# A change to a kernel

A Trainium2 kernel in Tile. Each change is traced through the code before it is run; then its result is given, and at the end why.

## The inputs

From the reference program:

~~~python
D_MODEL = 1024
BATCH = 1
SEQ = 256
DEPTH = 1
CTX_LEN = 256
GRID_W = 64
N_HEADS = 8
HEAD_DIM = 64
D_ATTN = N_HEADS * 2 * HEAD_DIM
D_HYENA = D_MODEL
SHORT_CONV = 3
FILTER_EMB = 33
FILTER_ORDER = 64
DECAY_TARGET = 1e-2
FAST_DECAY_PCT = 0.3
SLOW_DECAY_PCT = 1.5
D_FF = 2816
ROPE_THETA = 10000.0
Q_BLOCK = 128
N_MOD = 9
N_PROJ = 3 * D_HYENA + 3 * D_ATTN + 2 * D_MODEL
SPLITS = (3 * D_HYENA, 3 * D_HYENA + D_ATTN, 3 * D_HYENA + 2 * D_ATTN, 3 * D_HYENA + 3 * D_ATTN)
EPS = 1e-6
kernel_name = 'hybrid_hyena_diffattn_macaron_dit_layer'
_drawn_inputs = setup_inputs
def setup_inputs(seed: int = 0) -> dict:
    key = jax.random.key(seed)
    ks = jax.random.split(key, 32)
    f32 = jnp.float32
    def nrm(k, shape, scale):
        return jax.random.normal(k, shape, f32) * scale
    return {
        'x': nrm(ks[0], (BATCH, SEQ, D_MODEL), 1.0),
        'c': nrm(ks[1], (BATCH, D_MODEL), 1.0),
        'ctx': nrm(ks[2], (BATCH, CTX_LEN, D_MODEL), 1.0),
        'c_ctx': nrm(ks[3], (D_MODEL,), 1.0),
        'w_ada': nrm(ks[4], (DEPTH, D_MODEL, N_MOD * D_MODEL), 0.5 * D_MODEL ** -0.5),
        'b_ada': nrm(ks[5], (DEPTH, N_MOD * D_MODEL), 0.01),
        'norm_g': 1.0 + nrm(ks[6], (DEPTH, 6, D_MODEL), 0.02),
        'w_ff_in': nrm(ks[7], (DEPTH, 2, D_MODEL, 2 * D_FF), D_MODEL ** -0.5),
        'w_ff_out': nrm(ks[8], (DEPTH, 2, D_FF, D_MODEL), D_FF ** -0.5),
        'w_in': nrm(ks[9], (DEPTH, D_MODEL, N_PROJ), D_MODEL ** -0.5),
        'hy_conv_w': nrm(ks[10], (DEPTH, SHORT_CONV, 3 * D_HYENA), SHORT_CONV ** -0.5),
        'hy_conv_b': nrm(ks[11], (DEPTH, 3 * D_HYENA), 0.01),
        'filt_w1': nrm(ks[12], (DEPTH, FILTER_EMB, FILTER_ORDER), FILTER_EMB ** -0.5),
        'filt_b1': nrm(ks[13], (DEPTH, FILTER_ORDER), 0.1),
        'filt_w2': nrm(ks[14], (DEPTH, FILTER_ORDER, FILTER_ORDER), FILTER_ORDER ** -0.5),
        'filt_b2': nrm(ks[15], (DEPTH, FILTER_ORDER), 0.1),
        'filt_w3': nrm(ks[16], (DEPTH, FILTER_ORDER, FILTER_ORDER), FILTER_ORDER ** -0.5),
        'filt_b3': nrm(ks[17], (DEPTH, FILTER_ORDER), 0.1),
        'filt_w4': nrm(ks[18], (DEPTH, FILTER_ORDER, 2 * D_HYENA), FILTER_ORDER ** -0.5),
        'filt_freq': 1.0 + nrm(ks[19], (DEPTH, FILTER_ORDER), 0.01),
        'hy_bias': nrm(ks[20], (DEPTH, D_HYENA), 0.1),
        'lambda_q1': nrm(ks[21], (DEPTH, HEAD_DIM), 0.1),
        'lambda_k1': nrm(ks[22], (DEPTH, HEAD_DIM), 0.1),
        'lambda_q2': nrm(ks[23], (DEPTH, HEAD_DIM), 0.1),
        'lambda_k2': nrm(ks[24], (DEPTH, HEAD_DIM), 0.1),
        'subln_g': 1.0 + nrm(ks[25], (DEPTH, 2 * HEAD_DIM), 0.02),
        'w_hy_out': nrm(ks[26], (DEPTH, D_HYENA, D_MODEL), D_HYENA ** -0.5),
        'w_da_out': nrm(ks[27], (DEPTH, D_ATTN, D_MODEL), D_ATTN ** -0.5),
        'w_o': nrm(ks[28], (DEPTH, D_MODEL, D_MODEL), D_MODEL ** -0.5),
    }
def setup_inputs(seed=0):
    import zlib
    import numpy as np
    out = dict(_drawn_inputs(seed))
    spreads = {}
    factors = {'b_ada': 3.279,
     'norm_g': 5.021,
     'hy_conv_b': 8.0,
     'filt_b1': 7.565,
     'filt_b2': 7.394,
     'filt_b3': 5.297,
     'filt_freq': 8.0,
     'lambda_q1': 8.0,
     'lambda_k1': 8.0,
     'lambda_q2': 3.217,
     'subln_g': 8.0}
    for name, (base, spread) in spreads.items():
        noise = np.random.default_rng([zlib.crc32(name.encode()), seed]).standard_normal(out[name].shape)
        drawn = base * np.exp(spread * noise) if base else spread * noise
        out[name] = jnp.asarray(drawn.astype(out[name].dtype))
    for name, factor in factors.items():
        out[name] = (out[name] * factor).astype(out[name].dtype)
    return out
~~~

## The kernel

This version passes the check below. Parts that the changes do not touch are left out, as marked.

~~~python
import math
from contextlib import ExitStack
import numpy as np
import concourse.bass as bass
import concourse.tile as tile
from concourse import mybir
from concourse._compat import with_exitstack
F32 = mybir.dt.float32
F32R = mybir.dt.float32r
I32 = mybir.dt.int32
AF = mybir.ActivationFunctionType
ALU = mybir.AluOpType
AX = mybir.AxisListType
P = 128
D = 1024
KT = D // P
SEQ = 256
CTX = 256
T2 = SEQ + CTX
DFF = 2816
FT = DFF // P
NH = 8
EPS = 1e-6
GROUPS1 = [(0, 7), (7, 14), (14, 22)]
NE, NE2 = 3, 5
MAGIC = 12582912.0
# ... lines 27 to 29 left out
PI_BELOW = 3.1415925
NRAW, NG, NT = 4, 34, 13
WARM, WARM2, WARM3, WARM4 = 9, 2, 5, 5
NF, NF1 = 4, 2
ADA = [([0] * 3 + [2, 2, 1, 2], [1] * 8), ([3] * 5 + [4] * 2, [1] * 8), ([1] * 8, [0] * 8), ([1] * 2 + [0] * 6, [0] * 8)]
V_C, V_CC, V_NG, V_BA, V_CW, V_CB, V_HB, V_SG = 0, 8, 16, 64, 136, 208, 232, 240
V_LQ1, V_LK1, V_LQ2, V_LK2, V_FB, V_FF, V_MASK = 241, 242, 243, 244, 245, 248, 249
NV = 250
class InOrder:
    pin = True
    def __init__(self, tc, engine, always=False):
        self.tc, self.engine, self.always = tc, engine, always
    def __getattr__(self, name):
        op = getattr(self.engine, name)
        def issue(*args, **kwargs):
            r = op(*args, **kwargs)
            return self.tc.keep_in_program_order(r) if InOrder.pin or self.always else r
        return issue
@with_exitstack
def tile_layer(ctx: ExitStack, tc: tile.TileContext, A: dict, out: bass.AP):
    nc = tc.nc
    PSUM = bass.MemoryType.PSUM
    act, dve, pe = (InOrder(tc, e) for e in (nc.scalar, nc.vector, nc.tensor))
    dve_late, act_late = InOrder(tc, nc.vector, True), InOrder(tc, nc.scalar, True)
    const = ctx.enter_context(tc.tile_pool(name="const", bufs=1))
    wp = ctx.enter_context(tc.tile_pool(name="wp", bufs=3))
    gp = ctx.enter_context(tc.tile_pool(name="gp", bufs=1))
    pp = ctx.enter_context(tc.tile_pool(name="pp", bufs=8, space=PSUM))
    dram = ctx.enter_context(tc.tile_pool(name="dram", bufs=1, space=bass.MemoryType.DRAM))
    def ps(name):
        return pp.tile([P, 512], F32, tag="ps", name=name)
    def G(name, dt=F32):
        return gp.tile([P, 512], dt, tag="g", bufs=NG, name=name)
    def T(name, dt=F32):
        return gp.tile([P, 512], dt, tag="t", bufs=NT, name=name)
    def S(name, n, bufs=4):
        return gp.tile([P, n], F32, tag=f"s{n}", bufs=bufs, name=name)
    class Arr:
        def __init__(self, name, n, t, dt=F32):
            self.per, self.t, self.name, self.dt, self.tiles = 512 // t, t, name, dt, {}
        def at(self, k, t0=0, t1=None):
            i, o = k // self.per, (k % self.per) * self.t
            if i not in self.tiles:
                self.tiles[i] = G(self.name, self.dt)
            return self.tiles[i][:, o + t0:o + (self.t if t1 is None else t1)]
    vec = const.tile([P, NV], F32, name="vec")
    ident = const.tile([P, P], F32, name="ident")
    rn = const.tile([P, KT], F32, name="rn")
    sc = const.tile([P, 34], F32, name="sc")
    ch = const.tile([P, KT, 4], F32R, name="ch")
    c4 = const.tile([P, NF, 4], F32, name="c4")
    xs = const.tile([P, KT, SEQ], F32, name="xs")
    hh = const.tile([P, KT, T2], F32R, name="hh")
    hl = const.tile([P, KT, T2], F32R, name="hl")
    ones = const.tile([P, P], F32, name="ones")
    modall = const.tile([P, 2, 72], F32, name="modall")
    modx, modc = modall[:, 0, :], modall[:, 1, :]
    sel = const.tile([4, 2], F32, name="sel")
    lamc = const.tile([P, 2], F32, name="lamc")
    gsall = const.tile([P, 2, KT], F32, name="gsall")
    ssum = const.tile([P, 2 * NH], F32, name="ssum")
    ssq = const.tile([P, 184], F32, name="ssq")
    mhalf = const.tile([P, 8], F32, name="mhalf")
    rowdram = dram.tile([2, KT, P], F32, name="rowdram")
    kdram = dram.tile([P, 2, 4, 512], F32, name="kdram")
    cs = Arr("cs", KT, CTX)
    def flat(w):
        return w.rearrange("p k n -> p (k n)")
    plan = [("early", q, i) for q in range(4) for i in range(2)]
    for gi, (f0, f1) in enumerate(GROUPS1):
        for r in range(2 if gi == 2 else 1):
            plan.extend(("wi1", c, g) for c in range(max(f0, NE), f1) for g in range(2))
            plan.extend(("wo1", d, gi) for d in range(KT))
# ... lines 103 to 106 left out
    for h in range(NH):
        heads.append(("win", 24 + h))
        heads.append(("win", 32 + h))
        if h < 4:
            for d in (2 * h, 2 * h + 1):
                heads += [("win", 48 + d), ("whyo", d)]
        else:
            heads.append(("win", 56 + h - 4))
    for d in range(4, 8):
        heads += [("win", 56 + d), ("wdao", 0, d - 4)]
# ... lines 117 to 125 left out
    def source(u):
        if u[0] in ("early", "early2"):
            c0, c1 = ((0, 2), (2, NE))[u[2]]
            return A["wi1" if u[0] == "early" else "wi2"][c0:c1, :, :, 2 * u[1]:2 * u[1] + 2].rearrange("c g p k n -> p (c g) (k n)")
        if u[0] in ("wi1", "wi2"):
            return A[u[0]][u[1], u[2]]
# ... lines 132 to 141 left out
    held = [("wot", 1, 2), ("wot", 1, 3), ("wo2", 0, FT - 2), ("wo2", 1, FT - 2)]
    wt = []
    raws, ready, at = [], [], [0]
    def prefetch(upto, raw_upto):
        while len(raws) < min(raw_upto, len(plan)):
            src = source(plan[len(raws)])
            raw = wp.tile([P, 1024], F32, tag="raw", bufs=NRAW, name="raw")
            n = src.shape[1] * src.shape[2]
            nc.sync.dma_start(raw[:, :n].rearrange("p (k n) -> p k n", k=src.shape[1]), src)
            raws.append((raw, n))
        while len(ready) < min(upto, len(plan)):
            raw, n = raws[len(ready)]
            pool, bufs = (wt[0], 2) if plan[len(ready)] in held else (wp, 3)
            wh = pool.tile([P, 1024], F32R, tag="wh", bufs=bufs, name="wh")
            wl = pool.tile([P, 1024], F32R, tag="wl", bufs=bufs, name="wl")
            split(raw[:, :n], wh[:, :n], wl[:, :n])
            ready.append((wh, wl))
    def W(*u, ahead=3):
        i = at[0]
        assert plan[i] == u, (plan[i], u)
        at[0] += 1
        prefetch(i + ahead, i + 3)
        w, ready[i], raws[i] = ready[i], None, None
        return w
    side = []
    def pump(n=1):
        for _ in range(n):
            for g in list(side):
                try:
                    next(g)
                except StopIteration:
                    side.remove(g)
    def drain():
        while side:
            pump()
    def split(src, hi, lo):
        act.activation(hi, src, AF.Copy)
        dve.tensor_tensor(lo, src, hi.bitcast(F32), ALU.subtract)
    def mm3(o, ah, al, bh, bl, start, stop):
        pe.matmul(o, lhsT=ah, rhs=bh, start=start, stop=False)
        pe.matmul(o, lhsT=ah, rhs=bl, start=False, stop=False)
        pe.matmul(o, lhsT=al, rhs=bh, start=False, stop=stop)
    def quarter(q, outs, w, n, j0=0):
        for lo in range(2):
            for k in range(2):
                kk = 2 * q + k
                for j, o in enumerate(outs, j0):
                    c = slice((2 * j + k) * P, (2 * j + k + 1) * P)
                    if lo:
                        pe.matmul(o, lhsT=w[0][:, c], rhs=hl[:, kk, 0:n], start=False, stop=kk == KT - 1)
                    else:
                        pe.matmul(o, lhsT=w[0][:, c], rhs=hh[:, kk, 0:n], start=kk == 0, stop=False)
                        pe.matmul(o, lhsT=w[1][:, c], rhs=hh[:, kk, 0:n], start=False, stop=False)
    def project_pairs(o, w, pairs):
        n = len(pairs)
        for k in range(n):
            c = slice(k * P, (k + 1) * P)
            t = pairs[k].shape[1] // 2
            if k < n - 1:
                pe.matmul(o, lhsT=w[0][:, c], rhs=pairs[k], start=k == 0, stop=False)
            pe.matmul(o[:, :t], lhsT=w[1][:, c], rhs=pairs[k][:, :t], start=False, stop=False)
            if k == n - 1:
                pe.matmul(o, lhsT=w[0][:, c], rhs=pairs[k], start=False, stop=True)
    def both(o, dst):
        t = o.shape[1] // 2
        lo = T("half")[:, :t]
        act.activation(lo, o[:, t:], AF.Copy)
        dve.tensor_tensor(dst, o[:, :t], lo, ALU.add)
        return dst
    def project(o, w, moving, k0=0, k1=None):
        wh, wl = w
        n = len(moving)
        for k in range(k0, n if k1 is None else k1):
            bh, bl = moving[k]
            mm3(o, wh[:, k * P:(k + 1) * P], wl[:, k * P:(k + 1) * P], bh, bl, k == 0, k == n - 1)
    def tokens(t0, t1):
        return [(hh[:, k, t0:t1], hl[:, k, t0:t1]) for k in range(KT)]
    def arrs(ah, al):
        return [(ah.at(k), al.at(k)) for k in range(KT)]
    def rsqrt_cols(y, s, n, inv):
        m = S("rs_m", 8, 6)[:, :n]
        dve.tensor_scalar(m, s, inv, EPS, ALU.mult, ALU.add)
        nc.gpsimd.tensor_tensor(y, m, mhalf[:, 0:n], ALU.pow)
    def rsqrt_tok(s0, s1, early):
        inv = 1.0 / D
        if early:
            m0 = S("rt_m", 1, 10)
            dve.tensor_scalar(m0, s0, inv, EPS, ALU.mult, ALU.add)
            return m0
        m, y = s0, S("rt_y", 1, 10)
        dve.scalar_tensor_tensor(m, s1, inv, m, ALU.mult, ALU.add)
        nc.gpsimd.tensor_tensor(y, m, mhalf[:, 0:1], ALU.pow)
        return y
    def tok_sums(acc, t):
        st = ps("st")
        for i in range(t // P):
            pe.matmul(st[:, i:i + 1], lhsT=acc[:, i * P:(i + 1) * P], rhs=ones[:, 0:1], start=True, stop=True)
        return st[:, :t // P]
    def tok_bcast(y, n):
        bc = ps("bc")
        for i in range(n):
            pe.matmul(bc[:, i * P:(i + 1) * P], lhsT=y[:, i:i + 1].to_broadcast([P, P]), rhs=ident,
                             start=True, stop=True)
        return bc[:, :n * P]
    def rstd(acc, t):
        y = S("rs_y", 4, 6)[:, :t // P]
        rsqrt_cols(y, tok_sums(acc, t), t // P, 1.0 / D)
        return y
    def sumsq(acc, src, k, t):
        if k == 0:
            act.activation(acc, src, AF.Square)
        else:
            sq = T("sq")[:, :t]
            act.activation(sq, src, AF.Square)
            dve.tensor_tensor(acc, acc, sq, ALU.add)
    def modulated(src, rb, gs, sh, k, t0, t1):
        m = T("mod")[:, :t1 - t0]
        dve.tensor_tensor(m, src, rb, ALU.mult)
        act.activation(m, m, AF.Identity, bias=sh, scale=gs)
        split(m, hh[:, k, t0:t1], hl[:, k, t0:t1])
    def ffn_act(pg, t):
        sg = T("sg")[:, :t]
        act.activation(sg, pg[0], AF.Silu)
        dve.tensor_tensor(sg, sg, pg[1], ALU.mult)
        if t == T2:
            ah, al = G("ah", F32R), G("al", F32R)
        else:
            a = G("a", F32R)
            ah, al = a[:, :t], a[:, t:]
        split(sg, ah, al)
        return ah, al
    def ffn_in(w, c, t0, t1):
        pg = []
        for g in range(2):
            o = ps("ffi")[:, :t1 - t0]
            project(o, W(w, c, g), tokens(t0, t1))
            pg.append(o)
            if g == 0:
                pump()
        a = ffn_act(pg, t1 - t0)
        pump()
        return a
    def cols_pre(mod, norm, chunk, gs, k0=0, k1=KT):
        dve.scalar_tensor_tensor(gs[:, k0:k1], mod[:, (chunk + 1) * 8 + k0:(chunk + 1) * 8 + k1], 1.0,
                                       vec[:, V_NG + 8 * norm + k0:V_NG + 8 * norm + k1], ALU.add, ALU.mult)
        return gs
    def cols_post(mod, norm, chunk, half):
        hg = S("hg", 8, 6)
        dve.scalar_tensor_tensor(hg, mod[:, chunk * 8:(chunk + 1) * 8], half,
                                       vec[:, V_NG + 8 * norm:V_NG + 8 * norm + 8], ALU.mult, ALU.mult)
        return hg
# ... lines 293 to 296 left out
    for i in range(4):
        for k in range(2 * i, 2 * i + 2):
            cs.at(k)
        if i == 1:
            nc.sync.dma_start(ident, A["ident"])
        nc.sync.dma_start(xs[:, 2 * i:2 * i + 2], A["xc"][:, 2 * i:2 * i + 2, 0:SEQ])
        nc.sync.dma_start(cs.tiles[i].rearrange("p (k t) -> p k t", k=2), A["xc"][:, 2 * i:2 * i + 2, SEQ:T2])
    nc.sync.dma_start(sel, A["sel"])
    araw = {}
    def ada_load(q):
        for k in range(KT):
            araw[q, k] = G("araw")
            nc.sync.dma_start(araw[q, k], A["wada01"][q, :, k])
# ... lines 310 to 313 left out
    for r in range(2):
        s = sc[:, 8 * r:8 * r + 8]
        act.activation(ch[:, :, r], s, AF.Copy)
        dve.tensor_tensor(ch[:, :, 2 + r], s, ch[:, :, r].bitcast(F32), ALU.subtract)
        act.activation(c4[:, :, r], s[:, 0:NF], AF.Copy)
    s1 = ExitStack()
    fp = s1.enter_context(tc.tile_pool(name="fp", bufs=1))
    cb2 = [fp.tile([P, D], F32, name=f"cb{r}") for r in range(2)]
    def keep_warm(n):
        o = ps("warm")
        for _ in range(n):
            pe.matmul(o[:, 0:P], lhsT=ones, rhs=ones, start=True, stop=True)
    keep_warm(WARM)
    def fsin(dst, src, i):
        a, kk = T("fa")[0:64, 0:SEQ], T("fk")[0:64, 0:SEQ]
        dve.tensor_scalar(a, src, vec[0:64, V_FB + i:V_FB + i + 1], vec[0:64, V_FF:V_FF + 1], ALU.add, ALU.mult)
        dve.tensor_scalar(kk, a, 1.0 / (2 * math.pi), MAGIC, ALU.mult, ALU.add)
        dve.tensor_scalar(kk, kk, -MAGIC, None, ALU.add)
        for cc in (TWO_PI_1, TWO_PI_2, TWO_PI_3):
            dve.scalar_tensor_tensor(a, kk, -cc, a, ALU.mult, ALU.add)
        dve.tensor_scalar(a, a, PI_BELOW, -PI_BELOW, ALU.min, ALU.max)
        act.activation(dst, a, AF.Sin)
    def butterfly(w, eo, name):
        ev = T("ev")
        act.activation(ev, eo[0], AF.Copy)
        for j in range(2):
            v = T(name)
            if j == 0:
                dve.tensor_tensor(v, ev, eo[1], ALU.add)
            elif w == 0:
                dve.tensor_tensor(v, ev, eo[1], ALU.subtract)
            else:
                dve.tensor_tensor(v, eo[1], ev, ALU.subtract)
            yield 2 * w + j, v
    def filters():
# ... lines 349 to 368 left out
        h3 = T("h3", F32R)[:, 0:SEQ]
        act.activation(h3[0:64, :], hcur, AF.Copy)
        dve.tensor_tensor(h3[64:P, :], hcur, h3[0:64, :].bitcast(F32), ALU.subtract)
        w4 = [(G("w4h", F32R), G("w4l", F32R)) for _ in range(4)]
# ... lines 373 to 381 left out
        for cb in range(2):
            pd = []
            for tt in range(2):
                hf, hb = T("hf"), T("hb")
                for z, dst in ((0, hf), (1, hb)):
                    o = ps("fo")
                    r = slice(tt * P, (tt + 1) * P)
                    pe.matmul(o, lhsT=h3[:, r], rhs=w4[2 * z + cb][0], start=True, stop=False)
                    pe.matmul(o, lhsT=h3[:, r], rhs=w4[2 * z + cb][1], start=False, stop=True)
                    mk = vec[:, V_MASK:V_MASK + 1] if (z == 1 and tt == 0) else 1.0
                    dve.scalar_tensor_tensor(dst, o, mk, decay[2 * tt + cb], ALU.mult, ALU.mult)
                parts = []
                for op in (ALU.add, ALU.subtract):
# ... lines 395 to 397 left out
                    split(v, vh, vl)
                    parts.append((vh, vl))
                pd.append(parts)
                act.activation(hf, hf, AF.Abs)
                act.activation(hb, hb, AF.Abs)
                if tt == 0:
                    ab = T("ab")
                    dve.tensor_tensor(ab, hf, hb, ALU.add)
                else:
                    dve.tensor_tensor(ab, ab, hf, ALU.add)
                    dve.tensor_tensor(ab, ab, hb, ALU.add)
# ... lines 409 to 427 left out
    def bcast_c(r):
        for half in range(2):
            o = ps("cbc")
            for j in range(4):
                k = 8 * r + 4 * half + j
                pe.matmul(o[:, j * P:(j + 1) * P], lhsT=sc[:, k:k + 1].to_broadcast([P, P]), rhs=ident,
                          start=True, stop=True)
            act.activation(cb2[r][:, half * 512:(half + 1) * 512], o, AF.Copy)
    bcast_c(0)
    bcast_c(1)
    keep_warm(WARM2)
    arow, xr = {}, {}
    def ada_row(q):
        n = 4
        row = T("row")
        act.activation(row[0:n, :], arow[q][0:n, :], AF.Copy)
        arow[q] = row[0:n, :]
    def ada_split(q, k0=0):
        for k in range(k0, KT):
            ah, al = G("ah", F32R), G("al", F32R)
            split(araw[q, k], ah, al)
            araw[q, k] = ah, al
    def ada_quarter(q, k0=0):
        if k0 == 0 and q not in arow:
            arow[q] = ps("arow")
        for k in range(k0, KT):
            for i in range(2):
                pe.matmul(arow[q][0:4, :], lhsT=ch[:, k, :], rhs=araw[q, k][i], start=k == 0 and i == 0,
                          stop=k == KT - 1 and i == 1)
    def ada_raw(q, n):
        if q not in arow:
            arow[q] = ps("arow")
        for k in range(n):
            pe.matmul(arow[q][0:4, :], lhsT=c4[:, k, :], rhs=araw[q, k], start=k == 0, stop=False)
    def normed(q, rb):
        for k in (2 * q, 2 * q + 1):
            xr[k] = T("xr")
            dve.tensor_tensor(xr[k][:, 0:SEQ], xs[:, k, :], rb[:, 0:SEQ], ALU.mult)
            dve.tensor_tensor(xr[k][:, SEQ:T2], cs.at(k), rb[:, SEQ:T2], ALU.mult)
    def ada_cols(q):
# ... lines 468 to 480 left out
        for k in (k0, k0 + 1):
            for r in range(2):
                t = slice(r * SEQ, (r + 1) * SEQ)
                sh, gs = modall[:, r, k:k + 1], gsall[:, r, k:k + 1]
                if k == k0 and r == 1:
                    dve.tensor_scalar(hh[:, k, t], xr[k][:, t], gs, sh, ALU.mult, ALU.add)
                else:
                    act.activation(hh[:, k, t], xr[k][:, t], AF.Identity, bias=sh, scale=gs)
            for r in range(2):
# ... lines 490 to 493 left out
    arow[0] = ps("arow")
    pe.matmul(arow[0][0:4, :], lhsT=c4[:, 0, :], rhs=araw[0, 0], start=True, stop=False)
    y = rstd(acc, T2)
    for k in range(1, NF):
        pe.matmul(arow[0][0:4, :], lhsT=c4[:, k, :], rhs=araw[0, k], start=False, stop=False)
    ada_split(0, NF)
    bc = tok_bcast(y, 4)
# ... lines 501 to 505 left out
    rb = T("rb")
    act.activation(rb, bc, AF.Copy)
    ada_cols(0)
    ada_raw(1, NF1)
    pg = [ps("ffi") for _ in range(2 * NE)]
    acts = []
    for q in range(4):
        w = W("early", q, 0, ahead=2)
        if q < 3:
            ada_split(q + 1, NF1 if q == 0 else 0)
        if q < 2:
            ada_load(q + 2)
        n = 4 if q == 0 else 3
        quarter(q, pg[0:n], w, T2)
        w2 = W("early", q, 1, ahead=2)
        if q < 3:
            ada_quarter(q + 1, NF1 if q == 0 else 0)
            ada_row(q + 1)
            normed(q + 1, rb)
        if n == 3:
            quarter(q, pg[3:4], w, T2, 3)
        else:
            quarter(q, pg[4:5], w2, T2)
        if q < 3:
            ada_cols(q + 1)
        quarter(q, pg[n + 1:], w2, T2, n - 3)
    for c in range(NE):
        acts.append(ffn_act(pg[2 * c:2 * c + 2], T2))
    InOrder.pin = False
    side.append(filters())
    def ada(i):
        w = fp.tile([P, D], F32, tag="adaw", bufs=2, name="adaw")
        nc.sync.dma_start(w, A["wadaT"][i])
        junk = fp.tile([P, D], F32, tag="junk", bufs=1, name="junk")
        col = 16 + i
        for r, mod in ((0, modx), (1, modc)):
            if r == 0 or col < 40:
                dve_late.tensor_tensor_reduce(junk, w, cb2[r], 1.0, 0.0, ALU.mult, ALU.add, mod[:, col:col + 1])
# ... lines 544 to 556 left out
        for _ in range(wait):
            yield
        y = rstd(acc2, t)
        for _ in range(5):
# ... lines 561 to 568 left out
    def some_ada(n):
        nonlocal nada
        for i in range(nada, min(nada + n, 56)):
            ada(i)
        nada = min(nada + n, 56)
    def ffn1_out(gi, acts, d, t0, t1):
        o = ps("ffo")[:, :t1 - t0]
        project(o, W("wo1", d, gi), [(ah, al) for ah, al in acts])
        return o
    for gi, (f0, f1) in enumerate(GROUPS1[:2]):
        for c in range(max(f0, NE), f1):
            acts.append(ffn_in("wi1", c, 0, T2))
            some_ada(ADA[gi][0][c - f0])
        for d in range(KT):
            o = ffn1_out(gi, acts, d, 0, T2)
            if gi == 0:
                act.activation(hsb.at(d), o, AF.Copy)
            else:
                dve.tensor_tensor(hsb.at(d), o, hsb.at(d), ALU.add)
            pump()
# ... lines 589 to 595 left out
    for (t0, t1, mod, xat) in ((0, SEQ, modx, lambda d: xs[:, d, :]), (SEQ, T2, modc, cs.at)):
# ... lines 597 to 599 left out
        acts = []
        gi = 2 if t0 == 0 else 3
        for c in range(f0, f1):
            acts.append(ffn_in("wi1", c, t0, t1))
            some_ada(ADA[gi][0][c - f0])
        for d in range(KT):
# ... lines 606 to 611 left out
        drain()
        side.append(boundary(t0, t1, xat, acc1, hg, gs, mod[:, 24:32],
                             lambda d, t0=t0, t1=t1: hsb.at(d, t0, t1), wait=2))
    some_ada(56)
    dve_late.tensor_tensor(modx[:, 40:72], modx[:, 40:72], vec[:, V_BA + 40:V_BA + 72], ALU.add)
    s1.close()
    def proj_tile(m, t0, t1, name):
        o = ps(name)[:, :t1 - t0]
        project(o, W("win", m), tokens(t0, t1))
        return o
    s2 = ExitStack()
    mp = s2.enter_context(tc.tile_pool(name="mp", bufs=1))
    dfh = mp.tile([P, 4, P], F32R, name="dfh")
    dfl = mp.tile([P, 4, P], F32R, name="dfl")
    dh = mp.tile([P, 4, SEQ], F32R, name="dh")
    dl = mp.tile([P, 4, SEQ], F32R, name="dl")
    def conv(o, m, z):
        w = [vec[:, V_CW + 24 * j + m:V_CW + 24 * j + m + 1] for j in range(3)]
        act.activation(z, o, AF.Identity, bias=vec[:, V_CB + m:V_CB + m + 1], scale=w[1])
        dve.scalar_tensor_tensor(z[:, 1:SEQ], o[:, 0:SEQ - 1], w[0], z[:, 1:SEQ], ALU.mult, ALU.add)
        dve.scalar_tensor_tensor(z[:, 0:SEQ - 1], o[:, 1:SEQ], w[2], z[:, 0:SEQ - 1], ALU.mult, ALU.add)
        return z
    yhh, yhl = Arr("yhh", KT, SEQ, F32R), Arr("yhl", KT, SEQ, F32R)
    u, z0s = Arr("u", KT, SEQ), Arr("z0", KT, SEQ)
    def dft_consts():
        raw = T("craw")
        nc.sync.dma_start(raw, A["dft"])
        split(raw, flat(dfh), flat(dfl))
        for i in range(2):
            raw = T("craw")
            nc.sync.dma_start(raw, flat(A["idft"][:, 2 * i:2 * i + 2, :]))
            split(raw, flat(dh[:, 2 * i:2 * i + 2, :]), flat(dl[:, 2 * i:2 * i + 2, :]))
            yield
    def long_conv(cb):
# ... lines 646 to 649 left out
        for tt in range(2):
# ... lines 651 to 654 left out
            split(o, a, b)
            uhl.append((a, b))
        yield
        us, yf = {}, []
# ... lines 659 to 664 left out
        for c, s, op in ((0, 2, ALU.subtract), (2, 0, ALU.add), (1, 3, ALU.subtract), (3, 1, ALU.add)):
# ... lines 666 to 671 left out
            split(ta, a, b)
            yf.append((a, b))
            yield
            yield
            yield
        yf = [yf[0], yf[2], yf[1], yf[3]]
        for j in range(4):
# ... lines 679 to 683 left out
            y = T("y")[:, :SEQ]
            act.activation(y, u.at(chn), AF.Copy, scale=vec[:, V_HB + chn:V_HB + chn + 1])
            dve.scalar_tensor_tensor(y, o, rn[:, chn:chn + 1], y, ALU.mult, ALU.add)
            dve.tensor_tensor(y, y, z0s.at(chn), ALU.mult)
            split(y, yhh.at(chn), yhl.at(chn))
            yield
    for chn in range(KT):
# ... lines 691 to 694 left out
        pump()
    side.append(dft_consts())
    for chn in range(KT):
        conv(proj_tile(chn, 0, SEQ, "px0"), chn, z0s.at(chn))
# ... lines 699 to 708 left out
    for q in range(2):
        os_ = [ps("pva") for _ in range(4)]
        for k2 in range(4):
# ... lines 712 to 717 left out
            if k2 == 0:
                drain()
                side.append(long_conv(q))
            else:
                pump(3)
        for tt in range(4):
# ... lines 724 to 727 left out
    ap = s3.enter_context(tc.tile_pool(name="ap", bufs=2))
    rope = ap.tile([P, 2, SEQ], F32, tag="rope", bufs=1, name="rope")
    nc.sync.dma_start(rope, A["rope"])
    swap = [(i + 16) % 32 for i in range(32)]
    def rotate(o, dst):
        ra = T("ra")[:, :SEQ]
        dve.stream_shuffle(ra, o, swap)
        dve.tensor_tensor(ra, ra, rope[:, 1, :], ALU.mult)
        dve.tensor_tensor(dst, o, rope[:, 0, :], ALU.mult)
        dve.tensor_tensor(dst, dst, ra, ALU.add)
    odh, odl, osb = Arr("odh", NH, SEQ, F32R), Arr("odl", NH, SEQ, F32R), Arr("osb", NH, SEQ)
    thd, mhy = Arr("thd", KT, SEQ), Arr("mhy", KT, SEQ)
    def attend(h, qq, kk, kl):
        ps_, es, sms = [], [], []
        for qt in range(2):
            sm = S("sm", 6, 6)
            ss = [ps("sc") for _ in range(2)]
            for m in range(2):
                c0 = m * SEQ + qt * P
                pe.matmul(ss[m], lhsT=qq[:, c0:c0 + P], rhs=kk[m], start=True, stop=False)
            for m in range(2):
                r, c0 = slice(64 * m, 64 * m + 64), m * SEQ + qt * P
                pe.matmul(ss[m], lhsT=qq[r, c0:c0 + P], rhs=kl[r, :], start=False, stop=True)
            for m in range(2):
                s_ = ss[m]
                dve.tensor_reduce(sm[:, m:m + 1], s_, axis=AX.X, op=ALU.max, negate=True)
                e = T("e")
                act.activation(e, s_, AF.Exp, bias=sm[:, m:m + 1], accum_out=sm[:, 2 + m:3 + m])
                es.append(e)
            dve.reciprocal(sm[:, 4:6], sm[:, 2:4])
            e0, e1 = es[2 * qt:]
            dve.tensor_tensor(sm[:, 5:6], sm[:, 5:6], lamc[:, 1:2], ALU.mult)
            act.activation(e1, e1, AF.Copy, scale=sm[:, 5:6])
            dve.scalar_tensor_tensor(e0, e0, sm[:, 4:5], e1, ALU.mult, ALU.add)
            yield
        yield
        pts = [ps("pt"), ps("pt")]
        for kt in range(4):
            for qt in range(2):
                c0 = (kt % 2) * SEQ + qt * P
                pe.transpose(pts[kt // 2][:, c0:c0 + P], es[2 * qt][:, kt * P:(kt + 1) * P], ident)
        pt = []
        for i in range(2):
            pth = ap.tile([P, T2], F32R, name="pth")
            ptl = ap.tile([P, T2], F32R, name="ptl")
            split(pts[i], pth, ptl)
            pt.append((pth, ptl))
        yield
        o = ps("po")[:, :SEQ]
        for kt in range(4):
            pth, ptl = pt[kt // 2]
            k = kt % 2
            c0 = (h % 4) * P
            mm3(o, vh.at(2 * kt + h // 4, c0, c0 + P), vl.at(2 * kt + h // 4, c0, c0 + P),
                pth[:, k * SEQ:(k + 1) * SEQ], ptl[:, k * SEQ:(k + 1) * SEQ], kt == 0, kt == 3)
        osq = T("osq")[:, :SEQ]
        act.activation(osb.at(h), o, AF.Copy)
        act.activation(osq, o, AF.Square)
        yield
        dve.tensor_copy(ssum[:, 2 * h:2 * h + 2], tok_sums(osq, SEQ))
        if h % 4 != 3:
            return
        yb = S("oy", 8, 6)
        rsqrt_cols(yb, ssum[:, 2 * h - 6:2 * h + 2], 8, 1.0 / P)
        yield
        yield
        for i in range(4):
            hi = h - 3 + i
            bc = tok_bcast(yb[:, 2 * i:2 * i + 2], 2)
            dve.scalar_tensor_tensor(osb.at(hi), osb.at(hi), lamc[:, 0:1], bc, ALU.mult, ALU.mult)
            split(osb.at(hi), odh.at(hi), odl.at(hi))
    def later(n, g):
        for _ in range(n):
            yield
            yield
            yield
        yield from g
    def gate_hy(d):
        th = T("th")[:, :SEQ]
        act.activation(th, proj_tile(48 + d, 0, SEQ, "pgh"), AF.Tanh, scale=0.5)
        pump()
        o = ps("yhy")[:, :SEQ]
        project(o, W("whyo", d), arrs(yhh, yhl))
        dve.scalar_tensor_tensor(mhy.at(d), th, 1.0, o, ALU.add, ALU.mult)
        pump()
    def gate_da(d):
        act.activation(thd.at(d), proj_tile(56 + d, 0, SEQ, "pgd"), AF.Tanh, scale=0.5)
        pump()
    for h in range(NH):
        qk = T("qk")
        q, kr = qk[:, 0:SEQ], qk[:, SEQ:T2]
        rotate(proj_tile(24 + h, 0, SEQ, "pq"), q)
        qq = ap.tile([P, T2], F32R, name="qq")
        kk = [ap.tile([P, T2], F32R, name=f"kk{m}") for m in range(2)]
        rows = [slice(64 * m, 64 * m + 64) for m in range(2)]
        for m in range(2):
            c = slice(m * SEQ, (m + 1) * SEQ)
            act.activation(qq[rows[m], c], q[rows[m], :], AF.Copy, scale=0.125)
            dve.scalar_tensor_tensor(qq[rows[1 - m], c], q[rows[m], :], 0.125, qq[rows[m], c].bitcast(F32),
                                     ALU.mult, ALU.subtract)
        kp = proj_tile(32 + h, 0, T2, "pk")
        kl = ap.tile([P, T2], F32R, name="kl")
        rotate(kp[:, 0:SEQ], kr)
        kh = ap.tile([P, T2], F32R, tag="kh", bufs=1, name="kh")
        split(kp[:, SEQ:T2], kh[:, SEQ:T2], kl[:, SEQ:T2])
        split(kr, kh[:, 0:SEQ], kl[:, 0:SEQ])
        for m in range(2):
            for r in rows:
                nc.scalar.dma_start(kk[m][r, :].bitcast(F32), kh[rows[m], :].bitcast(F32))
        pump()
        if h < 4:
            for d in (2 * h, 2 * h + 1):
                gate_hy(d)
                if d == 2 * h:
                    side.append(later(3 if h == 0 else 0, attend(h, qq, kk, kl)))
        else:
            gate_da(h - 4)
            side.append(attend(h, qq, kk, kl))
    def da_out(half, i):
        w = W("wdao", half, i)
        o = ps("yda")
        for j in range(2):
            for k in range(4):
                c, kk = slice((4 * j + k) * P, (4 * j + k + 1) * P), 4 * half + k
                mm3(o[:, j * SEQ:(j + 1) * SEQ], w[0][:, c], w[1][:, c], odh.at(kk), odl.at(kk), k == 0, k == 3)
        for j in range(2):
            d = 2 * i + j
            g = T("mg")[:, :SEQ]
            dve.scalar_tensor_tensor(g, thd.at(d), 1.0, o[:, j * SEQ:(j + 1) * SEQ], ALU.add, ALU.mult)
            dve.tensor_tensor(mhy.at(d), g, mhy.at(d), ALU.add)
    for d in range(4, 8):
        gate_da(d)
        da_out(0, d - 4)
        pump()
    drain()
    gs6 = cols_pre(modx, 4, 6, S("gs6", 8, 6))
    mgb, hgb = [G("mgb") for _ in range(2)], [G("hgb") for _ in range(2)]
    xtok = [G("xtok") for _ in range(4)]
    TS = SEQ + 2
    def token_rows():
        for i in range(4):
            half, tt = i // 2, i % 2
            o = ps("xt")
            for j in range(4):
                pe.transpose(o[:, j * P:(j + 1) * P], xs[:, 4 * half + j, tt * P:(tt + 1) * P], ident)
            act.activation(xtok[i], o, AF.Copy)
            yield
    def factor_rows(i, col, rows):
        o = ps("rows")
        pe.transpose(o[0:KT, 0:P], col, ident)
        r = T("row")[0:KT, 0:P]
        act.activation(r, o[0:KT, 0:P], AF.Copy)
        nc.scalar.dma_start(rowdram[i], r)
        flat_row = rowdram[i].rearrange("k p -> (k p)")
        for half in range(2):
            nc.sync.dma_start(rows[half], flat_row[half * 512:(half + 1) * 512].partition_broadcast(P))
    factor_rows(0, cols_post(modx, 3, 5, 1.0), mgb)
    factor_rows(1, cols_post(modx, 5, 8, 0.5), hgb)
    side.append(token_rows())
    mgh, mgl = Arr("mgh", KT, SEQ, F32R), Arr("mgl", KT, SEQ, F32R)
    for i in range(4):
        da_out(1, i)
        for d in (2 * i, 2 * i + 1):
            act.activation(mgh.at(d), mhy.at(d), AF.Copy, scale=0.5)
            dve.scalar_tensor_tensor(mgl.at(d), mhy.at(d), 0.5, mgh.at(d).bitcast(F32), ALU.mult, ALU.subtract)
            pump()
    for i in range(2):
        sh = modx[:, 48:56]
        act.activation(hh[:, :, SEQ + i], sh, AF.Copy)
        dve.tensor_tensor(hl[:, :, SEQ + i], sh, hh[:, :, SEQ + i].bitcast(F32), ALU.subtract)
    drain()
    s3.close()
    wt.append(ctx.enter_context(tc.tile_pool(name="wt", bufs=1)))
    def token_units(os_, w, half, k2, tt, acts):
        wh, wl = w
        for k in range(2):
            ah, al = acts[2 * k2 + k]
            r, c = slice(tt * P, (tt + 1) * P), slice(k * 512, (k + 1) * 512)
            mm3(os_[half, tt], ah[:, r], al[:, r], wh[:, c], wl[:, c], 2 * k2 + k == 0, 2 * k2 + k == len(acts) - 1)
    def squares(o, s):
        act.activation(T("sq"), o, AF.Square, accum_out=s)
    def times_rows(o, rows):
        r = G("rowed")
        dve.tensor_tensor(r, o, rows, ALU.mult)
        return r
    def add_scaled(x_, r, y):
        dve.scalar_tensor_tensor(x_, r, y, x_, ALU.mult, ALU.add)
    InOrder.pin = True
    os_ = {}
    mg = arrs(mgh, mgl)
    ym, s0 = {}, {}
    for half in range(2):
        for tt in range(2):
            os_[half, tt] = ps("yo")
        if half == 1:
            break
        for k2 in range(4):
            w = W("wot", half, k2)
            for tt in range(2):
                token_units(os_, w, half, k2, tt, mg)
        for tt in range(2):
            squares(os_[0, tt], ssq[:, tt:tt + 1])
            ym[0, tt] = times_rows(os_[0, tt], mgb[0])
            s0[tt] = rsqrt_tok(ssq[:, tt:tt + 1], None, True)
    w2 = [W("wot", 1, k2, ahead=2 if k2 == 3 else 3) for k2 in range(4)]
    xT = [ps("xT") for _ in range(4)]
    for tt in range(2):
        for k2 in range(4):
            token_units(os_, w2[k2], 1, k2, tt, mg)
    def turn(tt, k):
        c0 = (k % 2) * SEQ + tt * P
        pe.transpose(xT[k // 2][:, c0:c0 + P], xtok[2 * (k // 4) + tt][:, (k % 4) * P:(k % 4 + 1) * P], ident)
    squares(os_[1, 0], ssq[:, 2:3])
    ym[1, 0] = times_rows(os_[1, 0], mgb[1])
    y3 = rsqrt_tok(s0[0], ssq[:, 2:3], False)
    for half in range(2):
        add_scaled(xtok[2 * half], ym[half, 0], y3)
    for half in range(2):
        squares(xtok[2 * half], ssq[:, 4 + 2 * half:5 + 2 * half])
    for k in range(KT):
        turn(0, k)
    prefetch(at[0] + 2, at[0] + 2)
    keep_warm(WARM4)
    squares(os_[1, 1], ssq[:, 3:4])
    y3 = rsqrt_tok(s0[1], ssq[:, 3:4], False)
    for c in (slice(0, 256), slice(256, 512)):
        add_scaled(xtok[1][:, c], ym[0, 1][:, c], y3)
    ym[1, 1] = times_rows(os_[1, 1], mgb[1])
    def next_input(k):
        o = xT[k // 2][:, (k % 2) * SEQ:(k % 2 + 1) * SEQ]
        act.activation(hh[:, k, 0:SEQ], o, AF.Copy, scale=gs6[:, k:k + 1])
        dve.scalar_tensor_tensor(hl[:, k, 0:SEQ], o, gs6[:, k:k + 1], hh[:, k, 0:SEQ].bitcast(F32),
                                 ALU.mult, ALU.subtract)
    xc = [G("xc") for _ in range(4)]
    xn = [G("xn", F32R) for _ in range(KT)]
    def renormed(k):
        m = T("mod")[:, :SEQ]
        dve.tensor_tensor(m, xc[k // 2][:, (k % 2) * SEQ:(k % 2 + 1) * SEQ], rb4, ALU.mult)
        act.activation(m, m, AF.Identity, bias=modx[:, 48 + k:49 + k], scale=gs6[:, k:k + 1])
        split(m, xn[k][:, :SEQ], xn[k][:, SEQ:])
    def ffn2_act(pg):
        cc = S("cc", 2)
        t = T("tgu")
        for g in range(2):
            dve.tensor_copy(cc[:, g:g + 1], pg[g][:, SEQ:SEQ + 1])
            dve.tensor_tensor(t[:, g * SEQ:(g + 1) * SEQ], pg[g][:, 0:SEQ], rb4, ALU.mult)
        sg = T("sg")[:, :SEQ]
        act.activation(sg, t[:, 0:SEQ], AF.Silu, bias=cc[:, 0:1])
        dve.scalar_tensor_tensor(sg, t[:, SEQ:T2], cc[:, 1:2], sg, ALU.add, ALU.mult)
        a = G("a", F32R)
        split(sg, a[:, :SEQ], a[:, SEQ:])
        return a[:, :SEQ], a[:, SEQ:]
    pg = []
    acts = []
    turn(1, 0)
    turn(1, 1)
    for q in range(4):
        next_input(2 * q)
        next_input(2 * q + 1)
        if q == 0:
            add_scaled(xtok[3], ym[1, 1], y3)
        for i in range(2):
            w = W("early2", q, i)
            if i == 0:
                act.activation(xc[q], xT[q], AF.Copy)
            if q == 0:
                pg.extend(ps("ffi")[:, :TS] for _ in range(2 * NE - 4 if i else 4))
            quarter(q, pg[4 * i:4 * i + 4], w, TS)
            if i == 0 and q < 3:
                turn(1, 2 * q + 2)
                turn(1, 2 * q + 3)
        InOrder.pin = False
        if q == 1:
            for i in (1, 3):
                squares(xtok[i], ssq[:, 4 + i:5 + i])
            s4, y4 = S("rs_y", 4, 6)[:, 0:2], S("rs_y", 4, 6)[:, 0:2]
            dve.tensor_tensor(s4, ssq[:, 4:6], ssq[:, 6:8], ALU.add)
            rsqrt_cols(y4, s4, 2, 1.0 / D)
    rb4 = T("rb4")[:, :SEQ]
    act.activation(rb4, tok_bcast(y4, 2), AF.Copy)
    for c in range(NE):
        acts.append(ffn2_act(pg[2 * c:2 * c + 2]))
    ho = {}
    def ffn2_in(c):
        pg = []
        if c >= NE2:
            for g in range(2):
                pg.append(ps("ffi"))
                project_pairs(pg[g], W("wi2", c, g), xn)
            t = T("tgu")
            sg = T("sg")[:, :SEQ]
            act.activation(sg, both(pg[0], t[:, :SEQ]), AF.Silu)
            dve.tensor_tensor(sg, both(pg[1], t[:, SEQ:]), sg, ALU.mult)
            a = G("a", F32R)
            split(sg, a[:, :SEQ], a[:, SEQ:])
            return a[:, :SEQ], a[:, SEQ:]
        for g in range(2):
            o = ps("ffi")[:, :TS]
            project(o, W("wi2", c, g), tokens(0, TS))
            pg.append(o)
            for k in range(4 * (c - NE) + 2 * g, 4 * (c - NE) + 2 * g + 2):
                renormed(k)
        return ffn2_act(pg)
    def ffn2_out(w, half, tt, f):
        for j in range(2):
            ah, al = acts[f + j]
            r, c = slice(tt * P, (tt + 1) * P), slice(j * 512, (j + 1) * 512)
            mm3(ho[half, tt], ah[:, r], al[:, r], w[0][:, c], w[1][:, c], f + j == 0, f + j == FT - 1)
    for c in range(NE, FT):
        acts.append(ffn2_in(c))
        if c % 2 == 1 and c < FT - 1:
            for half in range(2):
                w = W("wo2", half, c - 3)
                for tt in range(2):
                    if c == NE:
                        ho[half, tt] = ps("ho")
                    ffn2_out(w, half, tt, c - 3)
    InOrder.pin = True
    last = [[W("wo2", half, f) for half in range(2)] for f in (FT - 4, FT - 2)]
    hm = {}
    for half in range(2):
        ffn2_out(last[0][half], half, 0, FT - 4)
    ffn2_out(last[0][0], 0, 1, FT - 4)
    y5 = None
    def finish(tt, half, c0=0, c1=512):
        x_ = xtok[2 * half + tt][:, c0:c1]
        add_scaled(x_, hm[tt, half][:, c0:c1], y5)
        nc.sync.dma_start(out[tt * P:(tt + 1) * P, half * 512 + c0:half * 512 + c1], x_)
    for tt in range(2):
        for half in range(2):
            if tt == 1 and half == 1:
                ffn2_out(last[0][1], 1, 1, FT - 4)
            ffn2_out(last[1][half], half, tt, FT - 2)
            s = ssq[:, 8 + 2 * tt + half:9 + 2 * tt + half]
            squares(ho[half, tt], s)
            if half == 0:
                mh = rsqrt_tok(s, None, True)
            else:
                y5 = rsqrt_tok(mh, s, False)
            hm[tt, half] = times_rows(ho[half, tt], hgb[half])
        finish(tt, 0)
        if tt == 0:
            finish(0, 1)
    finish(1, 1, 0, 256)
    finish(1, 1, 256, 512)
def _tables():
    f8, f4 = np.float64, np.float32
    L = SEQ
    t = np.linspace(0.0, 1.0, L, dtype=f4)
    bands = 16
    w = (f4(2.0 * math.pi) * np.arange(L, dtype=f4) / f4(L))[:, None]
    f = np.linspace(1e-4, bands - 1, bands, dtype=f4)[None, :]
    fw = f * w
    z = np.concatenate([t[:, None], np.cos(fw), -np.sin(fw)], axis=-1).astype(f4)
    fz = np.zeros((64, L), f4)
    fz[:33] = z.T
    deltas = np.linspace(math.log(1e-2) / 1.5, math.log(1e-2) / 0.3, D, dtype=f4)
    decay = np.exp(-t[:, None] * np.abs(deltas)).astype(f4)
    decay = decay.reshape(P, 2, D)
    fz = np.concatenate([fz[:, 0::2], fz[:, 1::2]], axis=1)
    tt = np.arange(L)
    fq, half = 2 * np.arange(P) + 1, np.pi / (2 * L)
    ang = half * ((2 * np.arange(P)[:, None, None] + np.arange(2)[None, :, None]) * fq % (4 * L)).astype(f8)
    dft = np.concatenate([np.cos(ang), -np.sin(ang)], axis=1).reshape(P, 4 * P)
    ang = half * (np.stack([fq, 2 * L - fq], axis=1)[:, :, None] * tt % (4 * L)).astype(f8)
    idft = np.concatenate([np.cos(ang), -np.sin(ang)], axis=1) / L
    inv = f4(10000.0) ** (-np.arange(0, 32, 2, dtype=f4) / f4(32))
    r, col = np.meshgrid(np.arange(L // 64), np.arange(64), indexing="ij")
    pos = np.stack([r.reshape(-1), col.reshape(-1)]).astype(f4)
    a = (pos[:, None, :] * inv[None, :, None]).astype(f4).astype(f8)
    ct = np.broadcast_to(np.cos(a)[None, :, None], (2, 2, 2, 16, L)).reshape(P, L)
    sg = np.array([-1.0, 1.0])[None, None, :, None, None]
    stb = (np.broadcast_to(np.sin(a)[None, :, None], (2, 2, 2, 16, L)) * sg).reshape(P, L)
    rope = np.stack([ct, stb], axis=1)
    sel = np.array([[1, 0], [0, 1], [1, 0], [0, 1]])
    return {k: np.ascontiguousarray(v, dtype=f4) for k, v in dict(
        fz=fz, decay=decay, dft=dft, idft=idft, rope=rope, sel=sel, ident=np.eye(P)).items()}
def _pack(i):
    def cols(v):
        return np.asarray(v).reshape(-1, P).T
    def pad(v):
        v = np.asarray(v).reshape(-1)
        o = np.zeros((P, 1), v.dtype)
        o[:v.size, 0] = v
        return o
    a = {k: np.asarray(v) for k, v in i.items()}
    o = _tables()
    mask = np.ones((P, 1), np.float32)
    mask[0] = 0.0
    o["vec"] = np.concatenate([
        cols(a["c"]), cols(a["c_ctx"]), cols(a["norm_g"]), cols(a["b_ada"]), cols(a["hy_conv_w"]),
        cols(a["hy_conv_b"]), cols(a["hy_bias"]), cols(a["subln_g"]),
        pad(a["lambda_q1"]), pad(a["lambda_k1"]), pad(a["lambda_q2"]), pad(a["lambda_k2"]),
        pad(a["filt_b1"]), pad(a["filt_b2"]), pad(a["filt_b3"]), pad(a["filt_freq"]), mask], axis=1)
    assert o["vec"].shape == (P, NV)
    o["xc"] = np.concatenate([a["x"][0].T, a["ctx"][0].T], axis=1).reshape(KT, P, T2).transpose(1, 0, 2)
    wa = a["w_ada"][0]
    o["wada01"] = wa[:, :2 * D].reshape(KT, P, 2, 4, 256).transpose(3, 1, 0, 2, 4).reshape(4, P, KT, 512)
    o["wadaT"] = wa[:, 2 * D:].T.reshape(56, P, D)
    for n in range(2):
        o[f"wi{n + 1}"] = a["w_ff_in"][0, n].reshape(KT, P, 2, FT, P).transpose(3, 2, 1, 0, 4)
    o["wo1"] = a["w_ff_out"][0, 0].reshape(FT, P, KT, P).transpose(2, 1, 0, 3)
    o["wo2"] = a["w_ff_out"][0, 1].reshape(FT, P, 2, 512).transpose(2, 1, 0, 3)
    wi = a["w_in"][0]
    o["win"] = wi.reshape(KT, P, 64, P).transpose(2, 1, 0, 3)
    o["winv"] = wi[:, 5 * D:6 * D].reshape(KT, P, 2, 512).transpose(2, 1, 0, 3)
    o["wot"] = a["w_o"][0].reshape(KT, P, 2, 512).transpose(2, 1, 0, 3)
    o["whyo"] = a["w_hy_out"][0].reshape(KT, P, KT, P).transpose(2, 1, 0, 3)
    o["wdao"] = a["w_da_out"][0].reshape(2, 4, P, KT, P).transpose(0, 2, 3, 1, 4).reshape(2, P, 4 * KT, P)
    fw1 = np.zeros((64, 64), np.float32)
    fw1[:33] = a["filt_w1"][0]
    o["fzw"] = np.concatenate([o.pop("fz"), fw1, a["filt_w2"][0], a["filt_w3"][0]], axis=1)
    o["fw4"] = a["filt_w4"][0]
    return {k: np.ascontiguousarray(v) for k, v in o.items()}
def kernel(**inputs):
    import concourse.bacc as bacc
    from concourse.bass_utils import run_bass_kernel_spmd
    nc = bacc.Bacc("TRN2", target_bir_lowering=False, num_devices=1)
    packed = _pack(inputs)
    arrays, args = {}, {}
    for name, a in packed.items():
        arrays[f"in_{name}_dram"] = a
        args[name] = nc.dram_tensor(f"in_{name}_dram", a.shape, mybir.dt.from_np(a.dtype), kind="ExternalInput").ap()
    out = nc.dram_tensor("out_0_dram", (SEQ, D), F32, kind="ExternalOutput").ap()
    with tile.TileContext(nc) as tc:
        tile_layer(tc, args, out)
    r = run_bass_kernel_spmd(nc, [arrays], core_ids=[0])
    return np.asarray(r.results[0]["out_0_dram"])[None]
~~~

## The check

Each version is built for the chip and then run in the instruction-level simulator with its race detector on. The run must end, and the outputs must be finite and agree with the reference within bounds. A version can fail by a data race, a semaphore race, a deadlock, NaN or inf, wrong values, a read of memory that it has not written, or a refusal by the build. The simulator fills memory that was never written with NaN and refuses most reads of bytes that still belong to an earlier tile. Tile gives a tile its slot at its first write; tiles of one tag take their slots in the order in which the code first writes them, while other ready work may be reordered; a deadlock over slots is found when the kernel is built.

## Change 1, to the kernel above

~~~diff
--- before.py
+++ after.py
@@ -883,7 +883,8 @@
             nc.sync.dma_start(rows[half], flat_row[half * 512:(half + 1) * 512].partition_broadcast(P))
     factor_rows(0, cols_post(modx, 3, 5, 1.0), mgb)
     factor_rows(1, cols_post(modx, 5, 8, 0.5), hgb)
-    side.append(token_rows())
+    for _ in token_rows():
+        pass
     mgh, mgl = Arr("mgh", KT, SEQ, F32R), Arr("mgl", KT, SEQ, F32R)
     for i in range(4):
         da_out(1, i)
@@ -979,30 +980,33 @@
         return a[:, :SEQ], a[:, SEQ:]
     pg = []
     acts = []
-    turn(1, 0)
-    turn(1, 1)
+    for k in range(4):
+        turn(1, k)
+    next_input(0)
+    next_input(1)
+    add_scaled(xtok[3], ym[1, 1], y3)
     for q in range(4):
-        next_input(2 * q)
-        next_input(2 * q + 1)
-        if q == 0:
-            add_scaled(xtok[3], ym[1, 1], y3)
+        if q < 3:
+            next_input(2 * q + 2)
+            next_input(2 * q + 3)
         for i in range(2):
             w = W("early2", q, i)
-            if i == 0:
-                act.activation(xc[q], xT[q], AF.Copy)
+            if i == 0 and q < 3:
+                for j in (0, 1) if q == 0 else (q + 1,):
+                    act.activation(xc[j], xT[j], AF.Copy)
             if q == 0:
                 pg.extend(ps("ffi")[:, :TS] for _ in range(2 * NE - 4 if i else 4))
             quarter(q, pg[4 * i:4 * i + 4], w, TS)
-            if i == 0 and q < 3:
-                turn(1, 2 * q + 2)
-                turn(1, 2 * q + 3)
-        InOrder.pin = False
+            if i == 0 and q < 2:
+                turn(1, 2 * q + 4)
+                turn(1, 2 * q + 5)
         if q == 1:
             for i in (1, 3):
                 squares(xtok[i], ssq[:, 4 + i:5 + i])
             s4, y4 = S("rs_y", 4, 6)[:, 0:2], S("rs_y", 4, 6)[:, 0:2]
             dve.tensor_tensor(s4, ssq[:, 4:6], ssq[:, 6:8], ALU.add)
             rsqrt_cols(y4, s4, 2, 1.0 / D)
+    InOrder.pin = False
     rb4 = T("rb4")[:, :SEQ]
     act.activation(rb4, tok_bcast(y4, 2), AF.Copy)
     for c in range(NE):
~~~

### Trace

1. The hunks, in order.
 - Hunk 1: `side.append(token_rows())` becomes an immediate loop. It touches four `ps("xt")` PSUM tiles, `xs`, `ident` and the four `xtok` tiles of tag `g`.
 - Hunk 2a: before the q loop, `turn(1, 0)` to `turn(1, 3)` now run, then `next_input(0)`, `next_input(1)` and the `add_scaled` of `xtok[3]`. This touches `xT[0]`, `xT[1]`, `hh`, `hl` and `xtok[3]`.
 - Hunk 2b: trip q issues `next_input(2q+2)` and `next_input(2q+3)` for q < 3.
 - Hunk 2c: the `xc` copies become 0 and 1 at q=0, 2 at q=1, 3 at q=2.
 - Hunk 2d: turns inside the loop become 4,5 at q=0 and 6,7 at q=1.
 - Hunk 2e: `InOrder.pin = False` moves from the end of trip 0 to after the loop, so q=1..3 are pinned.

2. Hunk 1, data. Does `token_rows` read `xs` in the same state? The generator used to advance on the pumps of the `da_out(1, i)` loop. That loop writes `mhy`, `mgh`, `mgl` and PSUM `yda`, never `xs`. `drain()` stands before both forms, so earlier side work on `xs` (`boundary` is partly left out) is issued by then. The four transposes per tile fill all 512 columns, and the copy to `xtok[i]` reads only those. Values are unchanged. The later `pump()` and `drain()` find an empty list and do nothing.

3. Hunk 1, slots. First-write order in tag `g` changes: `xtok[0..3]` now come before the `mgh` and `mgl` tiles rather than among them. Can this starve against `NG` = 34? After the drain, the tiles still needed are at most `odh`+`odl` 8, `thd` 4, `mhy` 4, `mgb`+`hgb` 4, `xtok` 4, then `mgh`+`mgl` 8, which is 32. Other tiles (`vh`, `vl`, `osb`, `yhh`, `yhl`) have their printed last readers before this point. So `xtok` waits on nothing later than itself. In PSUM, each `xt` tile is freed by its own ACT copy.

4. Turns against readers, by hand. `turn(tt, k)` writes `xT[k // 2]` at column (k%2)·256 + tt·128.
 - Before the loop, `turn(0, 0..7)` has filled the tt=0 columns, and turns (1,0..3) complete `xT[0]` and `xT[1]`.
 - `next_input(0)`, `(1)` read `xT[0]`. Trip 0's `next_input(2)`, `(3)` read `xT[1]`. Both tiles are complete.
 - After the first quarter of trip 0, turns (1,4),(1,5) complete `xT[2]`; trip 1 reads it by `next_input(4)`, `(5)` and copies `xc[2]`.
 - Turns (1,6),(1,7) in trip 1 complete `xT[3]`; trip 2 runs `next_input(6)`, `(7)` and copies `xc[3]`.
 - Trip 3 issues none. `quarter(3)` reads `hh[:, 6]`, `hh[:, 7]` from trip 2.
 Every k and every `xc` index appears exactly once.

5. Source of the turns. k = 0..3 read `xtok[1]`, updated in two halves by `add_scaled(xtok[1][:, c], ...)` earlier. k = 4..7 read `xtok[3]`; its update now stands before the loop, ahead of `turn(1, 4)`. `y3` there still holds the tt=1 value, and `ym[1, 1]` is already written by `times_rows`. Columns `SEQ` and `SEQ+1` of `hh` and `hl`, read by `quarter` with TS = 258, are written before `s3.close()`.

6. PSUM slots: eight banks, while four `xT` and six `ffi` make ten. Is there a cycle?
 - The four `yo` tiles have their last readers (`squares`, `times_rows`) before the loop, and `warm` has no reader after its matmuls. `pg[0..3]` therefore find four banks.
 - `pg[4]` and `pg[5]` are first written in trip 0's second quarter and need `xT[0]` and `xT[1]`. Their last readers are `next_input(0..3)` and the copies `xc[0]`, `xc[1]`, all issued in trip 0 before the first quarter. The clause `(0, 1) if q == 0` provides exactly the second release.
 - `tok_bcast(y4, 2)` after the loop needs one bank; `xT[2]` and `xT[3]` are free after trip 2.

7. Longer pinning with the weight slots. Tag `wh`/`wl` in `wp` has 3 slots; call the early2 units e0..e7.
 - `prefetch(at[0] + 2, ...)` readies e1; e0 is already split by then. W(e0) splits e2 into the slot of `wot(1,1)`, whose matmuls are earlier on PE. ACT then reaches `xc[0]`, `xc[1]`.
 - W(e1) splits e3 into e0's slot, waiting for quarter(0, i=0), which needs `hh` 0,1 and `pg[0..3]`, all available.
 - W(e2) splits e4 into e1's slot, waiting for quarter(0, i=1), hence for `pg[4..5]`, hence for `xc[0]`, `xc[1]`, which precede that split in ACT order. Leaving `xc[1]` after W(e2) under pinning would have closed a loop; it has been moved ahead.
 - Middle trip: W(e4) at q=2 takes e3's slot, freed by quarter(1, i=1), which waits on nothing later.
 - Last: W(e7) splits e9 into e6's slot, after quarter(3, i=0).
 Even read as one program order across engines, each slot's last reader precedes its next first write.

8. Pinned block at q=1. `squares(xtok[1])` and `squares(xtok[3])` read finished tiles and write `ssq` columns 5 and 7; columns 4 and 6 come from the earlier tt=0 squares. DVE adds them, `rsqrt_cols` runs DVE then GpSimd on SBUF operands only, and `y4` is consumed after the loop. Nothing in trips 2 and 3 needs `y4`, so pinning makes no wait backwards.

9. Bank conflicts and accumulation bits. Copies and `next_input` read one `xT` bank from ACT and DVE. The Trainium skill's PSUM page says such pairs collide if unsynchronised; these are ordinary Tile accesses to one tile, so Tile orders them. `quarter(0)` gives each `pg` tile its `start` at kk=0 and each has its own bank, so a transpose into `xT[2]` between quarters clears no `ffi` bits.

10. Remaining tags. `xc` in `g`: at the copies `mgb` 2, `hgb` 2, `xtok` 4, `mgh`/`mgl` 8, `ym` 4, `xc` 4 give 24 of 34. `rb4`, used by `ffn2_act`, is still assigned before the first call. No operand changes shape or engine.

11. Weighing. The riskiest new access is the first write of `pg[5]` in trip 0 into the bank of `xT[1]` under full pinning; `for j in (0, 1) if q == 0 else (q + 1,)`, with turns 0..3 ahead of the loop, closes it. No read precedes its write, and indices cover every tile once. The forecast is a pass, with residual doubt on slot order in the scheduler.

Verdict before the run: it passes the check (chance of passing: 92 in 100).

### Result

The version passed the check.

## Why change 1 passed

A near version deadlocked:

~~~text
DeadlockException: Deadlock detected!
Tile ffi_8705 (needed by I-8708, InstMatmult from kernel.py::45) is waiting for a slot of tag 'ps' of pool 'pp' (bufs=8); all of that tag's slots are held by ffi_8668, ffi_8669, ffi_8670, ffi_8671, ffi_8704, xT_8545, xT_8546, xT_8547.
Tile wh_8724 (needed by I-8726, InstActivation from kernel.py::45) is waiting for a slot of tag 'wh' (without tag= or offset=, a tile's tag is its name) of pool 'wp' (bufs=3); all of that tag's slots are held by wh_8617, wh_8663, wh_8700.
[cut]
~~~

From that version to this one:

~~~diff
--- before.py
+++ after.py
@@ -884,5 +884,6 @@
     factor_rows(0, cols_post(modx, 3, 5, 1.0), mgb)
     factor_rows(1, cols_post(modx, 5, 8, 0.5), hgb)
-    side.append(token_rows())
+    for _ in token_rows():
+        pass
     mgh, mgl = Arr("mgh", KT, SEQ, F32R), Arr("mgl", KT, SEQ, F32R)
     for i in range(4):
@@ -991,6 +992,7 @@
         for i in range(2):
             w = W("early2", q, i)
-            if i == 0:
-                act.activation(xc[q], xT[q], AF.Copy)
+            if i == 0 and q < 3:
+                for j in (0, 1) if q == 0 else (q + 1,):
+                    act.activation(xc[j], xT[j], AF.Copy)
             if q == 0:
                 pg.extend(ps("ffi")[:, :TS] for _ in range(2 * NE - 4 if i else 4))
~~~

The rule comes from code and message: a `ps` bank passes on only after its tile's last reader, and while `InOrder.pin` is True what is issued through `act`, `dve` and `pe` keeps program order on its engine. Four `xT` and six `ffi` tiles share 8 banks, so in trip 0 `pg[4]` and `pg[5]` wait for `xT[0]` and `xT[1]`.

The fragile place is the last reader of `xT[1]`, the copy into `xc[1]`. Here `for j in (0, 1) if q == 0 else (q + 1,):` issues it before trip 0's first quarter.

The near version had `act.activation(xc[q], xT[q], AF.Copy)`, which puts that copy in trip 1 after `W("early2", 1, 0)`. That call splits the fifth early2 unit on ACT into the `wh` slot of the second, whose matmuls are trip 0's second quarter. Those wait for `pg[5]`, hence for `xT[1]`, whose reader sits behind the split on pinned ACT.

The message fits: `ffi_8705` waits while five `ffi` and three `xT` hold the banks, and `wh_8724` waits on `wh_8617`, `wh_8663`, `wh_8700`; likely these are `pg[5]`, `xT[1..3]`, the fifth unit and units two to four. In the original kernel `InOrder.pin = False` at the end of trip 0 left that split and copy unpinned, so the copy could go ahead.

On a chip. No chip run of this version is shown, and a pass in the simulator leaves that open.

The trace in hindsight. The forecast was right. Step 7 decided it: it walked the weight slots, found that the split in W(e2) waits on `pg[4..5]`, and named the loop that leaving `xc[1]` behind it would close, which is the near version's deadlock. Step 6 supplies the bank side. One statement there is false: "all issued in trip 0 before the first quarter"; `next_input(0)` and `next_input(1)` are issued before the loop, which releases the banks no later. Recounted and correct: 32 and 24 tiles of tag `g`, ten PSUM tiles for eight banks, the slot chain e3 on e0, e4 on e1, e9 on e6. Step 2 noted that `boundary` is partly left out; nothing rests on it. The pass settles the closing doubt about slot order at build time.

To carry over. When a change keeps engine order pinned over more loop trips, check that the last reader of each PSUM tile whose bank is needed stands ahead of any pinned weight split that waits on the matmuls needing that bank.
